# A change to a kernel

A Trainium2 kernel in raw Bass. Each change is traced through the code before it is run; then its result is given, and at the end why.

## The inputs

From the reference program:

~~~python
D_MODEL = 2048
BATCH = 1
SEQ = 256
DEPTH = 1
N_MIXERS = 2
N_HEADS = 16
HEAD_DIM = 128
N_KV_GROUPS = 4
HEADS_PER_GROUP = N_HEADS // N_KV_GROUPS
CMP_BLOCK = 32
CMP_STRIDE = 16
CMP_HIDDEN = 2 * HEAD_DIM
SEL_BLOCK = 64
SEL_TOPK = 16
WINDOW = 512
Q_BLOCK = 128
N_GATES = 3
KV_WIDTH = N_KV_GROUPS * HEAD_DIM
NSA_IN_COLS = N_HEADS * HEAD_DIM + 6 * KV_WIDTH + N_GATES * N_HEADS
REL_BUCKETS = 32
REL_MAX_DIST = 128
SSM_GROUP = 16
SSM_GROUPS = D_MODEL // SSM_GROUP
SSM_STATE = 64
D_FF = ((8 * D_MODEL + 2) // 3 + 255) // 256 * 256
N_NSA_LAYERS = (DEPTH + N_MIXERS - 1) // N_MIXERS
N_S5_LAYERS = DEPTH // N_MIXERS
RMS_EPS = 1e-6
NEG_INF = -1e30
FORCE_SCORE = 1e9
MIX_WIDTH = D_MODEL
BLOCK = 128
EPS = 1e-6
SWA_HEADS = 16
SWA_KV_HEADS = 2
SWA_HEAD_DIM = 64
SWA_GROUP = SWA_HEADS // SWA_KV_HEADS
WINDOW_2 = 128
MLA_HEADS = 8
MLA_Q_RANK = 384
MLA_KV_RANK = 128
MLA_NOPE_DIM = 128
MLA_ROPE_DIM = 64
MLA_V_DIM = 128
MLA_QK_DIM = MLA_NOPE_DIM + MLA_ROPE_DIM
def setup_inputs(seed=0):
    out = dict(first_inputs(seed))
    for name, value in second_inputs(seed + 1).items():
        if name != "x":
            out[name + "_2"] = value
    return out
def setup_inputs(seed=0):
    import zlib
    import numpy as np
    out = dict(_drawn_inputs(seed))
    spreads = {}
    factors = {'mix_norm_g': 7.388,
     'ffn_norm_g': 4.024,
     'final_norm_g': 2.806,
     'cmp_pos_k': 8.0,
     'b_mod_2': 3.729,
     'attn_norm_g_2': 8.0,
     'swa_sinks_2': 45.867,
     'rel_bias_2': 3.033,
     'mla_q_norm_g_2': 8.0,
     'mla_kv_norm_g_2': 8.0,
     'mlp_norm_g_2': 6.159,
     'final_norm_g_2': 7.775}
    for name, (base, spread) in spreads.items():
        noise = np.random.default_rng([zlib.crc32(name.encode()), seed]).standard_normal(out[name].shape)
        drawn = base * np.exp(spread * noise) if base else spread * noise
        out[name] = __import__('jax').numpy.asarray(drawn.astype(out[name].dtype))
    for name, factor in factors.items():
        out[name] = (out[name] * factor).astype(out[name].dtype)
    return out
~~~

## The kernel

This version passes the check below. Parts that the changes do not touch are left out, as marked.

~~~python
import math
from collections import deque
import numpy as np
import concourse.bass as bass
from concourse import mybir
F32 = mybir.dt.float32
F32R = mybir.dt.float32r
ALU = mybir.AluOpType
ACT = mybir.ActivationFunctionType
AX_X = mybir.AxisListType.X
S = 256
D = 2048
# ... lines 13 to 57 left out
class Plan:
# ... lines 59 to 63 left out
    def slab(self, kind, arg, w, row0, kts, c0, ncol, groups, x, per=None, base=0, cols=None):
# ... lines 65 to 91 left out
    def uses(self, unit, *banks):
        for b in banks:
            self.bank_turn[unit, b] = self.bank_count[b]
            self.bank_count[b] += 1
    def put(self, *unit):
        self.order.append(unit)
# ... lines 98 to 101 left out
def make_plan():
    P = Plan()
    slab, queue, put = P.slab, P.queue, P.put
# ... lines 105 to 140 left out
    ffn1, P.down1_end = [], []
# ... lines 142 to 150 left out
        P.down1z_up = len(P.parts)
# ... lines 152 to 182 left out
    ffn2, P.down2_end = [], []
# ... lines 184 to 196 left out
    P.chunk_at, P.laid = {}, {}
    for n, (s, k, nk, _) in enumerate(P.chunks):
        P.chunk_at[n] = P.laid.get(s["w"], 0)
        P.laid[s["w"]] = P.chunk_at[n] + 128 * nk * s["nc"]
    P.nsa_end, P.out1_end, P.ffn1_end, P.in2_end, P.out2_end = nsa_end, out1_end, ffn1_end, in2_end, out2_end
    count, xt, wide, feat, seen = [0, 0], 0, 0, 0, set()
# ... lines 203 to 219 left out
    st = dict(split=0, cursor=0, rate=1, due=0.0, parts=0, held=[], owed=0, gemv=0.0, credit=0.0)
# ... lines 221 to 252 left out
    def step():
        u = side.popleft()
        if u is None:
            return
        if callable(u):
            u()
        else:
            unit(*u)
# ... lines 261 to 284 left out
    def ahead(s, k):
        if s["arg"] >= 2:
            return KT
        step = k // 4 * 2 + s["arg"]
        if step < 2:
            return (4 + k, 8 + k // 2)[step]
        return 11 + (step - 2) * 2 + (k % 4 >= 2)
    def x_ready(s, k):
# ... lines 293 to 305 left out
        elif x in ("h2", "h3", "h5"):
            while have[x] <= k:
                step()
    def row_half(s, h):
        put("half", s["i"], h)
# ... lines 311 to 315 left out
        put("ones", n, P.bank_count[7])
    def finish_by_halves(s):
        which = {"down1z": "h4", "out2": "h6", "down2z": None}[s["kind"]]
        row_half(s, 0)
# ... lines 320 to 325 stand in the diff
                P.uses(("xturn", which, 12), 4, 5)
# ... lines 327 to 336 stand in the diff
        idle(6)
        unit("rowcast", 2 if which == "h4" else 3)
        idle(6)
        st["owed"] = 2
    def finish_slab(s):
        kind, m0 = s["kind"], s["arg"]
# ... lines 343 to 346 left out
        if kind == "silu" and s["hid"] == 0:
            while have["row"] < 1:
                step()
# ... lines 350 to 370 left out
        elif kind == "down2z":
# ... lines 372 to 374 left out
        for kk in range(a, z):
            part_of[n, kk] = (u, a, z)
    P.part_of = part_of
# ... lines 378 to 399 left out
        for kk in range(nk):
# ... lines 401 to 464 left out
    P.split_no, P.put_no = {}, {}
# ... lines 466 to 468 left out
    P.hl_free = hl_free
# ... lines 470 to 542 left out
    for m0 in range(0, KT, 4):
# ... lines 544 to 567 left out
class Waits:
    def __init__(self, e):
        self.e, self.seen = e, {}
    def wait_ge(self, sem, v):
        if v > self.seen.get(sem.num, 0):
            self.seen[sem.num] = v
            self.e.wait_ge(sem, v)
def build(nc, A, out):
    P = make_plan()
# ... lines 577 to 580 left out
    slab_end = {}
    for n, (s, k, nk, last) in enumerate(CHUNKS):
        slab_end[s["i"]] = part_end[n]
    at = [BASE]
    def sem(name):
        return nc.alloc_semaphore(name)
    def sb(name, shape, dt=F32, offset=None):
        size = int(np.prod(shape[1:])) * 4
        if offset is None:
            offset = at[0]
            at[0] += (size + 31) // 32 * 32
        return nc.alloc_sbuf_tensor_at("m_" + name, shape, dt, offset=offset)
# ... lines 593 to 612 left out
    relb = sb("relb", [33, 16])
    stat = sb("stat", [128, 3, 6, 4])
    cst = sb("cst", [128, 4, 32])
    rstdc = sb("rstdc", [128, 2])
# ... lines 617 to 623 stand in the diff
    R16b = sb("R16b", [16, 384])
    at[0] = (at[0] + 63) // 64 * 64
    big_at = at[0]
    xT = sb("xT", [128, KT, S])
    X = sb("X", [128, 2, D], offset=big_at)
# ... lines 629 to 638 left out
        return sb(name, shape, dt, offset=U + int(kb * KB))
# ... lines 640 to 669 left out
    GROW = un("GROW", [128, D], 64)
    JUNK = un("JUNK", [128, 512], 72)
    GATED = un("GATED", [128, 2, 512], 72)
# ... lines 673 to 693 left out
    YROW = un("YROW", [128, 2, D], 48)
    JUNK2 = sb("JUNK2", [128, 512], offset=acc_at + 6 * KB)
    JUNK3 = un("JUNK3", [128, 512], 20)
    GROW2 = sb("GROW2", [128, D], offset=acc_at)
    region = [nc.alloc_psum_tensor(f"region{i}", [128, 2, 512], F32) for i in range(2)]
    bank = {i: nc.alloc_psum_tensor(f"bank{i}", [128, 512], F32) for i in range(4, 8)}
# ... lines 700 to 705 left out
    l_x = [sem(f"l_x{i}") for i in range(5)]
    l_ident, l_gain, l_consts, l_tabs, l_w2 = [sem(n) for n in ("l_ident", "l_gain", "l_consts", "l_tabs", "l_w2")]
    l_raw = [sem(f"l_raw{i}") for i in range(NRAW)]
    l_table = [sem("l_tableA"), sem("l_tableB")]
    l_biasA, l_biasB, l_rope, l_out = sem("l_biasA"), sem("l_biasB"), sem("l_rope"), sem("l_out")
# ... lines 711 to 717 stand in the diff
        "p_kcc", "p_vcc", "p_cscore", "p_cturn", "p_scores", "p_turn", "p_values", "p_vrows", "p_latent", "p_xturn", "p_row")]
    b_out = {b: sem(f"b_out{b}") for b in range(4, 8)}
    r_out = [sem("r_out0"), sem("r_out1")]
    a_h1, a_hi, a_right, a_cact, a_cexp, a_exp, a_hsplit, a_h3, a_silu, a_hid = [sem(n) for n in (
        "a_h1", "a_hi", "a_right", "a_cact", "a_cexp", "a_exp", "a_hsplit", "a_h3", "a_silu", "a_hid")]
    a_std, a_norm, a_sumsq, a_final, a_lat, a_vb, a_q, a_put, a_store = [sem(n) for n in (
        "a_std", "a_norm", "a_sumsq", "a_final", "a_lat", "a_vb", "a_q", "a_put", "a_store")]
    v_set, v_h1, v_feat, v_scaled, v_lo, v_x, v_mod, v_rstd, v_vzero, v_pc0, v_cmp, v_cp = [sem(n) for n in (
        "v_set", "v_h1", "v_feat", "v_scaled", "v_lo", "v_x", "v_mod", "v_rstd", "v_vzero", "v_pc0", "v_cmp", "v_cp")]
    v_nm, v_sk, v_step, v_p, v_hsplit, v_h3, v_hid, v_hidlo, v_ht, v_norm, v_gained, v_stat, v_spread = [sem(n) for n in (
        "v_nm", "v_sk", "v_step", "v_p", "v_hsplit", "v_h3", "v_hid", "v_hidlo", "v_ht", "v_norm", "v_gained", "v_stat", "v_spread")]
    v_gates, v_sinks, v_latlo, v_rope, v_gmul, v_yg, v_store = [sem(n) for n in (
        "v_gates", "v_sinks", "v_latlo", "v_rope", "v_gmul", "v_yg", "v_store")]
    a_zhi, a_cright, a_gelu, v_zlo = [sem(n) for n in ("a_zhi", "a_cright", "a_gelu", "v_zlo")]
    v_z = sem("v_z")
    a_rowsq = sem("a_rowsq")
    v_warm, p_warm = sem("v_warm"), sem("p_warm")
    a_gl, a_gates, v_gsum, v_hidv = [sem(n) for n in ("a_gl", "a_gates", "v_gsum", "v_hidv")]
    o_zero = sem("o_zero")
    free_sem = {0: r_out[0], 1: r_out[1], "x": v_x}
    def halves(s):
        return [region[s["reg"]][:, b, :] for b in range(2)]
    def left(s):
        return region[s["reg"]][:, :, 0:S]
    def right(s):
        return region[s["reg"]][:, :, S:2 * S]
# ... lines 744 to 756 left out
    def name_slab(kind, arg=0):
        return next(s for s in SLABS if s["kind"] == kind and s["arg"] == arg)
    def freed(kind, arg=0):
        s = name_slab(kind, arg)
        return free_sem[s["free"][0]], s["free"][1]
    def ready(kind, arg=0):
# ... lines 763 to 772 left out
    def tensor_program(e):
# ... lines 774 to 784 left out
        def bank_empty(unit, b):
            w.wait_ge(b_out[b], turn_no(unit, b))
# ... lines 787 to 826 left out
        def half_of_part(s, u, a, z, k, turn, fin):
            tiles = [tile_of(s, k + kk) for kk in range(a, z)]
# ... lines 829 to 832 left out
            for i, (xh, _) in enumerate(tiles):
                for _, c, b, off, width in s["groups"]:
                    stop = fin and turn == 1 and i == z - a - 1
                    if pairs:
                        mm = e.matmul(region[s["reg"]][:, b, :], hi[:, i, c:c + 128],
                                      both[:, k + a + i, :, :].rearrange("p a s -> p (a s)"), start=k + a + i == 0, stop=stop,
                                      skip_group_check=True)
                    else:
                        mm = e.matmul(region[s["reg"]][:, b, 0:S], lo[:, i, c:c + 128], xh, start=False, stop=stop,
# ... lines 842 to 848 stand in the diff
                w.wait_ge(a_hi, u + 1)
                w.wait_ge(v_lo, u + 1)
            if s["kind"] == "cmp":
                if k + kk == 0:
                    w.wait_ge(v_zlo, s["arg"] + 1)
                    bank_empty(("cmp", s["arg"]), 4)
            elif k + kk == 0 and s["i"] >= 2:
                before, value = SLABS[s["i"] - 2]["free"]
                w.wait_ge(free_sem[before], value)
            kx, x = k + kk, s["x"]
            if s["groups"] is WIDE and s["by_part"]:
                if (kk - a) % 2:
                    half_of_part(s, u, a, z, k, (kk - a) // 2, last and z == nk)
                return
            xh, xl = tile_of(s, kx)
            wh, wl = [t[:, 0:(z - a) * s["nc"]].rearrange("p (k n) -> p k n", k=z - a)[:, kk - a, :] for t in (WHI[u % 4], WLO[u % 4])]
            by_halves = s["tail"] and k + 4 * s["tail"] >= s["kts"]
            opened = set()
            for g, (kind, c, b, off, width) in enumerate(s["groups"]):
                if by_halves and g != half:
                    continue
                start = k + kk == 0 and b not in opened
                opened.add(b)
                fin = last and kk == nk - 1
                if kind == "c":
                    for i, wv in enumerate((wh, wl)):
                        mm = e.matmul(bank[4][0:120, 0:256], ZHL[s["arg"]][:, kx, :, :].rearrange("p a s -> p (a s)"), wv, start=start and i == 0,
                                      stop=fin and i == 1, skip_group_check=True)
                    continue
                if kind == "s":
# ... lines 879 to 884 stand in the diff
                    e.matmul(o, wh[:, c:c + 128], both, start=start, stop=fin, skip_group_check=True)
                    mm = e.matmul(o[:, 0:S], wl[:, c:c + 128], xh, start=False, stop=fin, skip_group_check=True)
                    continue
                for i, (wv, xv) in enumerate(((wh, xh), (wh, xl), (wl, xh))):
                    if kind == "f":
                        lhs, rhs = wv[:, c:c + 128], xv
                    elif kind[0] == "t":
                        lhs, rhs = xv[:, 128 * int(kind[1]):128 * int(kind[1]) + 128], wv[:, c:c + width]
                    else:
# ... lines 894 to 900 stand in the diff
                mm.then_inc(p_part, 1)
        def scores(i):
            w.wait_ge(b_out[4], turn_no(("scores", i), 4))
# ... lines 904 to 910 left out
            elif i < 24:
# ... lines 912 to 915 left out
                for blk, o, n in ((0, 0, 128), (1, 128, 256)):
                    for par in range(2):
                        rows = slice(64 * par, 64 * par + 64)
# ... lines 919 to 942 left out
        def values(i):
# ... lines 944 to 956 left out
            elif i < 24:
                w.wait_ge(b_out[5], filled(("vrows",), 5))
                w.wait_ge(b_out[6], filled(("turn", i, 1), 6))
                for k, c in ((0, 0), (1, 128)):
                    for par in range(2):
                        out_rows = slice(64 * par, 64 * par + 64)
                        ins = e.matmul(o[out_rows, c:S], Vpad2[:, (i - 16) // 4, par, k, out_rows], pt[:, par, 2 * c:S + c],
# ... lines 964 to 975 left out
        def rows_turned(which, m0, halves=(0, 1)):
            src = XG if which == "h4" else X
            for h in halves:
                w.wait_ge(*quarter(which, m0, h))
            bank_empty(("xturn", which, m0), 4)
            bank_empty(("xturn", which, m0), 5)
            for i in range(4):
                for h in halves:
                    m = m0 + i
                    tp = e.transpose(bank[4 + i // 2][:, S * (i % 2) + 128 * h:S * (i % 2) + 128 * h + 128],
                                     src[:, h, 128 * m:128 * m + 128], ident[:, :])
            if 1 in halves:
                tp.then_inc(p_xturn, 1)
        for name, *arg in ORDER:
            if name == "mm":
                weights(*arg)
            elif name == "scores":
                scores(*arg)
            elif name == "turn":
# ... lines 995 to 997 left out
            elif name == "ones":
                n, turn_of_bank = arg
                w.wait_ge(b_out[7], turn_of_bank)
                for _ in range(n):
# ... lines 1002 to 1007 stand in the diff
                which, m0, h = arg
                rows_turned(which, m0, (h,))
            elif name == "rowcast":
                r, = arg
                bank_empty(("rowcast", r), 6)
# ... lines 1013 to 1016 left out
            elif name == "toep":
                bank_empty(("toep",), 5)
                bank_empty(("toep",), 7)
# ... lines 1020 to 1024 left out
            elif name == "gates":
                w.wait_ge(*freed("gl"))
                bank_empty(("gates",), 5)
                e.transpose(bank[5][:, 0:96], glT[0:96, 0:128], ident[0:96, 0:96])
                e.transpose(bank[5][:, 96:192], glT[0:96, 128:256], ident[0:96, 0:96]).then_inc(p_gates, 1)
            elif name == "cmpturn":
                kv, = arg
                bank_empty(("cmpturn", kv), 4)
# ... lines 1033 to 1036 left out
            elif name == "kcc":
                w.wait_ge(l_w2, 32)
                w.wait_ge(a_gelu, 2)
                bank_empty(("kcc",), 4)
# ... lines 1041 to 1081 left out
    def quarter(which, m0, h):
# ... lines 1083 to 1089 left out
    def hid_buffers_free(w, s):
        h = s["hid"]
        if h < 12:
            w.wait_ge(p_part, P.out1_end)
        elif h < 22:
            w.wait_ge(p_part, P.down1_end[0])
        elif h < 34:
            w.wait_ge(p_part, P.out2_end)
        else:
            w.wait_ge(p_part, P.down2_end[0 if h < 44 else 1])
# ... lines 1100 to 1121 left out
    out_rows = out[0].rearrange("(t p) d -> p t d", p=128)
    def scalar_program(e):
# ... lines 1124 to 1130 left out
        def evac(s):
            kind, reg, out_sem = s["kind"], halves(s), r_out[s["reg"]]
            if kind[:3] in ("out", "dow"):
                return
            w.wait_ge(p_part, slab_end[s["i"]])
            if kind in ("vs", "vw"):
# ... lines 1137 to 1141 left out
                e.activation(dst[:, 1, :], reg[1][:, :], ACT.Copy, scale=rstdc[:, 1:2]).then_inc(out_sem, 1)
            elif kind == "gl":
                e.activation(glT[0:96, :], reg[0][0:96, S:2 * S], ACT.Copy).then_inc(a_gl, 1)
            elif kind in ("kc", "vc", "ks", "kw", "q", "qa"):
                if kind in ("ks", "kw"):
                    w.wait_ge(l_table[0], 16)
                elif kind == "q":
                    w.wait_ge(p_part, slab_end["cmp1"])
# ... lines 1150 to 1168 left out
            elif kind == "ka":
# ... lines 1170 to 1173 left out
                e.activation(vT2[:, :], reg[0][:, S:2 * S], ACT.Copy).then_inc(out_sem, 1)
            elif kind == "cq":
                for m in range(2):
                    e.activation(CQH[:, m, :], reg[0][:, S * m:S * m + S], ACT.Copy, scale=gq[:, m:m + 1])
                e.activation(CSQ[:, 0:2, :], two(reg[0]), ACT.Square).then_inc(a_lat, 1)
# ... lines 1179 to 1196 left out
        for u in ORDER:
# ... lines 1198 to 1264 left out
            elif name == "cmpend":
                kv, = arg
                w.wait_ge(p_part, slab_end[f"cmp{kv}"])
# ... lines 1268 to 1303 left out
            elif name == "turn":
# ... lines 1305 to 1310 left out
                elif i < 16:
                    w.wait_ge(p_part, slab_end["cmp1"])
                e.activation(pt[:, br, :], bank[6][:, 0:384], ACT.Copy).then_inc(b_out[6], 1)
            elif name == "out":
                i, = arg
                w.wait_ge(p_values, i + 1)
                if i in P.put_no:
                    w.wait_ge(p_part, P.hl_free(*head_tile(i)))
# ... lines 1319 to 1322 left out
            elif name == "hsplit":
                x, k, n = arg
                w.wait_ge(b_out[7], filled(("values", k + n - 1 + (16 if x == "h5" else 0)), 7))
                w.wait_ge(p_part, P.hl_free(x, k))
                src = qT if x == "h2" else qaT
                e.activation(HI[:, k:k + n, :], src[:, k:k + n, :], ACT.Copy).then_inc(a_hsplit, 1)
            elif name in ("xturn", "turnout"):
                which, m0 = arg
                w.wait_ge(p_xturn, turned_no(which, m0))
# ... lines 1332 to 1339 left out
                else:
                    if which == "h6":
                        w.wait_ge(p_values, 32)
                    w.wait_ge(v_gates, 1 if which == "h4" else 2)
# ... lines 1344 to 1355 left out
            elif name in ("sumsq", "sqhalf"):
# ... lines 1357 to 1364 left out
                else:
                    w.wait_ge(p_part, P.down2_end[1])
                for h in hs:
                    w.wait_ge(v_x, name_slab(kind, m0)["x0"] + h + 1)
                    w.wait_ge(a_sumsq, {0: 0, 2: 24, 3: 32}[stage] + m0 // 2 + h)
                    e.activation(junk[:, :], X[:, h, 128 * m0:128 * m0 + 512], ACT.Square,
                                 accum_out=sums[:, stage, h, m0 // 4:m0 // 4 + 1]).then_inc(a_sumsq, 1)
            elif name in ("gained", "gainhalf"):
                m0, *hs = arg
                for h in hs or (0, 1):
                    w.wait_ge(v_x, name_slab("down1z", m0)["x0"] + h + 1)
                    w.wait_ge(a_sumsq, 8 + m0 + 2 * h)
                    e.activation(JUNK[:, :], X[:, h, 128 * m0:128 * m0 + 512], ACT.Square,
                                 accum_out=sums[:, 0, h, m0 // 4:m0 // 4 + 1]).then_inc(a_sumsq, 1)
                    w.wait_ge(a_sumsq, 9 + m0 + 2 * h)
                    w.wait_ge(v_gained, m0 // 2 + h + 1)
                    e.activation(JUNK[:, :], XG[:, h, 128 * m0:128 * m0 + 512], ACT.Square,
                                 accum_out=sums[:, 1, h, m0 // 4:m0 // 4 + 1]).then_inc(a_sumsq, 1)
            elif name == "stat":
                r, = arg
                w.wait_ge(v_stat, r)
# ... lines 1386 to 1388 left out
                elif r == 2:
                    e.activation(std2c[:, :], std2c[:, :], ACT.Sqrt, bias=eps2c[:, 0:1]).then_inc(a_std, 1)
                    root(stdc[:, :], total[:, 0, :], D).then_inc(a_std, 1)
                else:
                    root(stdc[:, :], total[:, 0, :], D).then_inc(a_std, 1)
            elif name == "final":
                m0, = arg
                w.wait_ge(v_rstd, 2)
                for h in range(2):
                    ins = e.activation(X[:, h, 128 * m0:128 * m0 + 512], XG[:, h, 128 * m0:128 * m0 + 512], ACT.Copy,
                                       scale=rstdc[:, h:h + 1])
                ins.then_inc(a_final, 1)
            elif name == "norm":
                x, m = arg
                w.wait_ge(v_ht, product_no(x, m))
                w.wait_ge(p_part, P.ffn1_end if x == "h4" else P.out2_end)
                sh = mod[:, m:m + 1] if x == "h4" else mod[:, 48 + m:49 + m]
# ... lines 1406 to 1411 stand in the diff
                root(stdc[:, h:h + 1], total[:, 0, h:h + 1], D).then_inc(a_std, 1)
            elif name == "store":
                h, = arg
# ... lines 1415 to 1423 stand in the diff
        e.memset(eps2c[:, :], EPS * EPS).then_inc(v_set, 1)
        e.memset(epsc[:, :], EPS).then_inc(v_set, 1)
        e.memset(eps192c[:, :], 192 * EPS)
# ... lines 1427 to 1429 left out
        n_step, n_gated = [0], [0]
        def step(ins):
            ins.then_inc(v_step, 1)
            n_step[0] += 1
        def stepped():
            w.wait_ge(v_step, n_step[0])
        def add_rows(s, hs):
            kind, reg = s["kind"], halves(s)
            c = slice(128 * s["arg"], 128 * s["arg"] + 512)
            if kind in ("out1", "down1", "down1z"):
                w.wait_ge(l_xrows, 16)
                w.wait_ge(a_sumsq, {"out1": 0, "down1": 8, "down1z": 8}[kind])
                w.wait_ge(p_xturn, {"out1": 0, "down1": 4, "down1z": 4}[kind])
                for h in hs:
                    e.tensor_tensor(X[:, h, c], reg[h][:, :], X[:, h, c], ALU.add).then_inc(v_x, 1)
            else:
# ... lines 1446 to 1449 left out
                else:
                    w.wait_ge(l_row[2], 16)
                    w.wait_ge(a_sumsq, 32)
                    w.wait_ge(p_xturn, 12)
                for h in hs:
                    e.tensor_tensor(GATED[:, h, :], reg[h][:, :], GROW[:, c], ALU.mult).then_inc(v_gmul, 1)
                for h in hs:
                    n_gated[0] += 1
                    w.wait_ge(v_gmul, n_gated[0])
                    e.tensor_tensor(X[:, h, c], GATED[:, h, :], X[:, h, c], ALU.add).then_inc(v_x, 1)
        def evac(s):
            kind, reg, out_sem = s["kind"], halves(s), r_out[s["reg"]]
            if kind in ("vs", "vw", "ka"):
                return
            w.wait_ge(p_part, slab_end[s["i"]])
            if kind == "gl":
                w.wait_ge(a_gl, 1)
                e.tensor_tensor(glT[0:96, :], reg[0][0:96, 0:S], glT[0:96, :], ALU.add).then_inc(out_sem, 1)
            if s["groups"] is WIDE:
                w.wait_ge(a_right, s["wide"])
            if kind in ("kc", "vc", "ks", "kw", "q"):
                dst = feat_tiles(s)
                e.tensor_tensor(dst, left(s), dst, ALU.add).then_inc(out_sem, 1)
            elif kind == "qa":
                dst = feat_tiles(s)
                e.scalar_tensor_tensor(dst, left(s), 0.125, dst, ALU.mult, ALU.add).then_inc(out_sem, 1)
            elif kind in ("out1", "down1", "down1z", "out2", "down2", "down2z"):
                add_rows(s, (0, 1))
            elif kind == "silu":
                h = s["hid"]
                sa = quarter_of(SA, h)
                e.tensor_tensor(sa, left(s), sa, ALU.add).then_inc(out_sem, 1)
                w.wait_ge(out_sem, s["free"][1])
                w.wait_ge(b_out[6], filled(("rowcast", 1), 6))
                e.tensor_tensor(sa, sa, by_token(rstd, 2), ALU.mult).then_inc(v_scaled, 1)
            elif kind == "glu":
                h = s["hid"]
                ht = quarter_of(HT, h)
                e.tensor_tensor(ht, left(s), ht, ALU.add).then_inc(out_sem, 1)
                w.wait_ge(out_sem, s["free"][1])
                e.tensor_tensor(ht, ht, by_token(rstd, 2), ALU.mult).then_inc(v_scaled, 1)
                w.wait_ge(v_scaled, 2 * h + 2)
                w.wait_ge(a_silu, h + 1)
                e.tensor_tensor(ht, ht, quarter_of(SA, h), ALU.mult).then_inc(v_hid, 1)
            elif kind == "relu":
                h = s["hid"]
                sa = quarter_of(SA, h)
                e.tensor_tensor(sa, left(s), sa, ALU.add).then_inc(out_sem, 1)
# ... lines 1498 to 1502 left out
                e.scalar_tensor_tensor(quarter_of(HT, h), sa, 0.0, sa, ALU.max, ALU.mult).then_inc(v_hid, 1)
            elif kind == "cq":
                for m in range(3):
                    w.wait_ge(a_lat, m // 2 + 1)
                    ins = e.scalar_tensor_tensor(CQL[:, m, :], reg[m // 2][:, S * (m % 2):S * (m % 2) + S], gq[:, m:m + 1],
                                                 CQH[:, m, :].bitcast(F32), ALU.mult, ALU.subtract)
                ins.then_inc(out_sem, 1)
            elif kind == "ukv":
# ... lines 1511 to 1514 left out
                e.tensor_tensor(knT[:, 2 * j:2 * j + 2, :], two(reg[0]), by_token(rstd, 2), ALU.mult).then_inc(out_sem, 1)
            elif kind == "ckv":
                w.wait_ge(a_lat, 3)
                e.scalar_tensor_tensor(CQL[:, 3, :], reg[0][:, 0:S], gkv[:, 0:1], CQH[:, 3, :].bitcast(F32),
                                       ALU.mult, ALU.subtract).then_inc(v_latlo, 1)
# ... lines 1520 to 1522 left out
                e.tensor_tensor(ropeU[0:64, :], reg[1][64:128, 0:S], sinT[64:128, :], ALU.mult).then_inc(out_sem, 1)
                w.wait_ge(out_sem, s["free"][1])
                e.tensor_tensor(KRpad[0:64, 0, :], ropeT[0:64, :], ropeU[0:64, :], ALU.add)
                e.tensor_tensor(KRpad[64:128, 1, :], ropeT[0:64, :], ropeU[0:64, :], ALU.add).then_inc(v_rope, 1)
            elif kind == "uq":
# ... lines 1528 to 1534 left out
                e.tensor_tensor(ropeU[:, :], reg[1][:, S:2 * S], sinT[:, :], ALU.mult).then_inc(out_sem, 1)
                w.wait_ge(out_sem, s["free"][1])
                e.tensor_tensor(qrT[:, j, :], ropeT[:, :], ropeU[:, :], ALU.add).then_inc(v_rope, 1)
        for u in ORDER:
            name, *arg = u
            if name == "h1":
# ... lines 1541 to 1544 left out
                for m in range(*XTILES[i]):
                    ins = e.scalar_tensor_tensor(LO[:, m, :], xT[:, m, :], g_mix[:, m:m + 1], HI[:, m, :].bitcast(F32),
                                                 ALU.mult, ALU.subtract)
                ins.then_inc(v_h1, 1)
            elif name == "split":
# ... lines 1550 to 1555 left out
                if u >= 4:
                    w.wait_ge(p_part, u - 3)
# ... lines 1558 to 1569 left out
            elif name == "half":
                s, h = SLABS[arg[0]], arg[1]
                if h == 0:
                    w.wait_ge(p_first, {"down1z": 1, "out2": 2, "down2z": 3}[s["kind"]])
                else:
                    w.wait_ge(p_part, slab_end[s["i"]])
                add_rows(s, (h,))
            elif name == "feat":
                s = SLABS[arg[0]]
                dst = feat_tiles(s)
                w.wait_ge(r_out[s["reg"]], s["free"][1])
                w.wait_ge(b_out[6], filled(("rowcast", 0), 6))
                e.scalar_tensor_tensor(dst, dst, 128.0 ** -0.5 if s["kind"] == "q" else 1.0, by_token(rstd, 2), ALU.mult,
                                       ALU.mult).then_inc(v_feat, 1)
# ... lines 1584 to 1603 left out
            elif name == "makez":
# ... lines 1605 to 1611 left out
                for g in range(4):
# ... lines 1613 to 1615 left out
                    ins = e.tensor_tensor(o, win, pos, ALU.add)
                ins.then_inc(v_z, 1)
            elif name == "gates":
# ... lines 1619 to 1622 left out
                e.tensor_tensor(gsum[:, :, :], halves_of[:, :, 1, :], gsum[:, :, :], ALU.add).then_inc(b_out[5], 1)
# ... lines 1624 to 1628 left out
            elif name == "cmpturn":
# ... lines 1630 to 1632 left out
                e.tensor_tensor(hidT[:, kv, :, :], block_sums(0), hidT[:, kv, :, :], ALU.add).then_inc(b_out[4], 1)
# ... lines 1634 to 1636 left out
            elif name == "vcc":
# ... lines 1638 to 1644 left out
                w.wait_ge(p_part, slab_end["cmp1"])
                e.memset(Pc[:, :, :, :], 0.0).then_inc(v_pc0, 1)
            elif name == "cscore":
# ... lines 1648 to 1656 left out
                for b in range(2):
                    src = bank[6][:, 60 * b:60 * b + 60].rearrange("p (h c) -> p h c", c=15)[:, :, 0:ncm[b]]
                    ins = e.tensor_tensor(pv[b], src, cv[b], ALU.add)
# ... lines 1660 to 1681 left out
                for b in range(2):
                    ins = e.tensor_tensor(pv[b], pv[b], spread(c4[:, 1, b, :], ncm[b]), ALU.mult)
                ins.then_inc(v_cp, 1)
            elif name == "soft1":
# ... lines 1686 to 1690 left out
                elif i < 16:
                    w.wait_ge(p_part, slab_end["cmp1"])
                else:
                    w.wait_ge(a_sumsq, 24)
# ... lines 1695 to 1722 left out
                e.tensor_scalar(stt[:, 1, some], stt[:, 0, some], -1.0, None, ALU.mult).then_inc(v_nm, 1)
                if 16 <= i < 24:
                    w.wait_ge(v_nm, i + 1)
                    e.tensor_tensor(stt[:, 4, :], stt[:, 1, :], SK[:, i - 16, :], ALU.add).then_inc(v_sk, 1)
# ... lines 1727 to 1750 left out
            elif name == "hsplit":
                x, k, n = arg
                w.wait_ge(b_out[7], filled(("values", k + n - 1 + (16 if x == "h5" else 0)), 7))
                w.wait_ge(p_part, P.hl_free(x, k))
# ... lines 1755 to 1758 left out
            elif name == "xturn":
                which, m0 = arg
                if which == "h3":
                    w.wait_ge(p_xturn, turned_no(which, m0))
                    for i in range(4):
                        m = m0 + i
                        w.wait_ge(a_h3, m0 + 2 * (i // 2) + 2)
                        ins = e.scalar_tensor_tensor(H3L[:, m, :], two(bank[4 + i // 2])[:, i % 2, :], g_ffn[:, m:m + 1],
                                                     H3H[:, m, :].bitcast(F32), ALU.mult, ALU.subtract)
                        if i % 2:
                            ins.then_inc(b_out[4 + i // 2], 1)
            elif name in ("gained", "gainhalf"):
                m0, *hs = arg
                w.wait_ge(l_row[0], 16)
                for h in hs or (0, 1):
                    c = slice(128 * m0, 128 * m0 + 512)
                    w.wait_ge(v_x, name_slab("down1z", m0)["x0"] + h + 1)
                    w.wait_ge(p_part, P.down1z_up)
                    e.tensor_tensor(XG[:, h, c], X[:, h, c], GROW[:, c], ALU.mult).then_inc(v_gained, 1)
            elif name in ("sumsq", "sqhalf"):
                stage, m0, *hs = arg
                if stage == 3:
                    c = slice(128 * m0, 128 * m0 + 512)
# ... lines 1782 to 1784 left out
                    for h in hs or (0, 1):
                        w.wait_ge(v_x, name_slab("down2z", m0)["x0"] + h + 1)
                        e.tensor_tensor(YROW[:, h, c], X[:, h, c], GROW2[:, c], ALU.mult).then_inc(v_yg, 1)
            elif name == "stat":
                r, = arg
                if r > 0:
# ... lines 1791 to 1803 stand in the diff
                    w.wait_ge(a_std, 3)
                    step(e.reciprocal(rstd2c[:, :], std2c[:, :]))
                    row = rstd2c
                elif r == 0:
# ... lines 1808 to 1811 left out
                else:
                    w.wait_ge(a_std, {1: 2, 3: 5}[r])
                    step(e.reciprocal(rstdc[:, :], stdc[:, :]))
                    row = rstdc
                stepped()
                for h in range(2):
                    e.tensor_scalar(std[:, 128 * h:128 * h + 128], ones[:, :], row[:, h:h + 1], None, ALU.mult).then_inc(v_spread, 1)
# ... lines 1819 to 1828 stand in the diff
                w.wait_ge(l_tabs, 64)
                for j in range(4):
                    ins = e.tensor_copy(SK[:, :, j], sinkr[:, j % 2:16:2])
                ins.then_inc(v_sinks, 1)
            elif name == "factors":
                i, = arg
                w.wait_ge(v_mod, 16 * (2, 5)[i])
                g, c, own = ((G1c, 16, g_att2), (G2c, 64, g_mlp2))[i]
                e.scalar_tensor_tensor(g[:, :], mod[:, c:c + 16], 1.0, own, ALU.add, ALU.mult).then_inc(v_gates, 1)
            elif name == "norm":
                x, m = arg
                base, sh = (0, 0) if x == "h4" else (16, 48)
                def low(k):
                    w.wait_ge(a_norm, base + k + 1)
                    e.scalar_tensor_tensor(LO[:, k, :], HT[k % 8 // 4][:, k % 4, :], mod[:, sh + k:sh + k + 1],
                                           HI[:, k, :].bitcast(F32), ALU.add, ALU.subtract).then_inc(v_norm, 1)
                if x == "h4":
                    w.wait_ge(a_hid, 22)
                    w.wait_ge(v_hidlo, 22)
                    w.wait_ge(p_part, P.ffn1_end)
                else:
                    w.wait_ge(p_part, P.out2_end)
# ... lines 1851 to 1854 left out
                if n:
# ... lines 1856 to 1866 left out
                    e.tensor_tensor(HT[first % 8 // 4][:, first % 4:first % 4 + n, :], XGT[:, first:first + n, :], root,
                                    ALU.mult).then_inc(v_ht, 1)
                if m > 0 and m != 2:
                    low(m - 1)
                if m == KT - 1:
                    low(m)
# ... lines 1873 to 1881 stand in the diff
        sk = A["swa_sinks_2"][0]
        w.wait_ge(l_x[3], 16)
        e.dma_start(ident[:, :], A["c_ident"]).then_inc(l_ident, 16)
        e.dma_start(OH[:, :], A["c_onehot"]).then_inc(l_tabs, 16)
# ... lines 1886 to 1894 left out
        for name, *arg in ORDER:
            if name == "table_out":
# ... lines 1897 to 1899 left out
                w.wait_ge(p_part, part_end[c - 1])
                e.dma_start(toep[t], (R16a, R16b)[t][:, :]).then_inc(l_table[t], 16)
            elif name == "table_in":
                i, c = arg
                w.wait_ge(l_table[0], 16)
                w.wait_ge(p_part, part_end[c - 1])
                e.dma_start(biasA[:, 4 * i:4 * i + 4, :], from_table(toep[0], 4 * i, 4)).then_inc(l_biasA, 16)
            elif name == "xload":
                w.wait_ge(a_h1, 5)
                w.wait_ge(v_h1, 5)
                e.dma_start(X[:, :, :], A["x_rows"]).then_inc(l_xrows, 16)
                e.dma_start(CROW[:, :], row_of(A["c_2"][0])).then_inc(l_crow, 16)
            elif name == "out" and arg == [15]:
                w.wait_ge(p_values, 16)
                e.dma_start(GROW[:, :], row_of(A["final_norm_g"][0])).then_inc(l_row[0], 16)
# ... lines 1915 to 1918 left out
            elif name == "out" and arg == [31]:
                w.wait_ge(p_values, 32)
                w.wait_ge(l_gate[0], 16)
                e.dma_start(GROW[:, :], row_of(gate_rows[0])).then_inc(l_row[1], 16)
            elif name == "rowcast" and arg == [3]:
                w.wait_ge(v_x, name_slab("out2", 12)["x0"] + 2)
                w.wait_ge(l_gate[1], 16)
                e.dma_start(GROW[:, :], row_of(gate_rows[1])).then_inc(l_row[2], 16)
                w.wait_ge(a_sumsq, 32)
                e.dma_start(GROW2[:, :], row_of(A["final_norm_g_2"][0])).then_inc(l_row[3], 16)
            elif name == "atload":
                w.wait_ge(p_part, P.ffn1_end)
# ... lines 1931 to 1945 left out
    def sync_program(e):
        w = Waits(e)
        for n, (what, index) in enumerate(P.loads):
# ... lines 1949 to 1961 left out
                cells = nk * s["nc"]
                src, dst = chunk_of(A[s["w"]], P.chunk_at[index], cells), raw[:, 0:cells]
            else:
# ... lines 1965 to 1981 stand in the diff
            tensor_program(e)
        @block.scalar
        def _(e):
# ... lines 1985 to 1996 left out
    P = make_plan()
# ... lines 1998 to 2035 left out
~~~

## The check

Each version is built for the chip and then run in the instruction-level simulator with its race detector on. The run must end, and the outputs must be finite and agree with the reference within bounds. A version can fail by a data race, a semaphore race, a deadlock, NaN or inf, wrong values, a read of memory that it has not written, or a refusal by the build. The simulator fills memory that was never written with NaN and refuses most reads of bytes that still belong to an earlier tile.

## Change 1, to the kernel above

~~~diff
--- before.py
+++ after.py
@@ -320,6 +320,17 @@
         if which is None:
             put("stat4", 0)
             put("store", 0)
+        if which is None:
+            for n, kk in st["held"]:
+                put("mmq", n, kk, 0)
+            put("tail", 0)
+            for n, kk in st["held"]:
+                put("mmq", n, kk, 1)
+            put("tail", 1)
+            st["held"].clear()
+            put("stat4", 1)
+            put("store", 1)
+            return
         for j, (n, kk) in enumerate(st["held"]):
             put("mm2", n, kk)
             if which and j == 2:
@@ -327,10 +338,6 @@
                 put("turnhalf", which, 12, 0)
         st["held"].clear()
         row_half(s, 1)
-        if which is None:
-            put("stat4", 1)
-            put("store", 1)
-            return
         idle(5)
         put("turnhalf", which, 12, 1)
         put("stat", 2 if which == "h4" else 3)
@@ -617,7 +624,7 @@
     stdc = sb("stdc", [128, 2])
     rstd2c = sb("rstd2c", [128, 2])
     std2c = sb("std2c", [128, 2])
-    sums = sb("sums", [128, 4, 2, 4])
+    sums = sb("sums", [128, 4, 2, 5])
     total = sb("total", [128, 2, 2])
     sumx = sb("sumx", [128, 2])
     spare = sb("spare", [128, 1])
@@ -711,7 +718,7 @@
     l_xrows, l_crow = sem("l_xrows"), sem("l_crow")
     l_row = [sem(n) for n in ("l_row_final", "l_row_out2", "l_row_down2", "l_row_final2")]
     l_gate = [sem("l_gate_out2"), sem("l_gate_down2")]
-    p_first = sem("p_first")
+    p_first, v_xtail, v_ytail = sem("p_first"), sem("v_xtail"), sem("v_ytail")
     p_part, p_toep, p_gates, p_cmpturn = [sem(n) for n in (
         "p_part", "p_toep", "p_gates", "p_cmpturn")]
     p_kcc, p_vcc, p_cscore, p_cturn, p_scores, p_turn, p_values, p_vrows, p_latent, p_xturn, p_row = [sem(n) for n in (
@@ -842,7 +849,7 @@
                                       skip_group_check=True)
             if turn == 1:
                 mm.then_inc(p_part, 1)
-        def weights(n, kk, half=0):
+        def weights(n, kk, half=0, quarter=None):
             s, k, nk, last = CHUNKS[n]
             u, a, z = P.part_of[n, kk]
             if kk == a and not s.get("by_part"):
@@ -879,6 +886,8 @@
                     mm = e.matmul(region[s["reg"]][0:96, 0, :], stacked(u, z - a)[:, kk - a, :, :],
                                   HL[:, kx, :, :].rearrange("p a s -> p (a s)"), start=start, stop=fin, skip_group_check=True)
                     continue
+                if quarter is not None:
+                    c, off, width = c + 256 * quarter, off + 256 * quarter, 256
                 o = region[s["reg"]][:, b, off:off + width]
                 if kind == "w":
                     both = (H3 if x == "h3" else HL)[:, kx, :, :].rearrange("p a s -> p (a s)")
@@ -894,7 +903,7 @@
                         lhs = xv[:, 128 * int(kind[1]):128 * int(kind[1]) + 128]
                         rhs = wv.rearrange("p (h c) -> p h c", h=2)[:, :, 128:256]
                     mm = e.matmul(o, lhs, rhs, start=start and i == 0, stop=fin and i == 2, skip_group_check=True)
-            if by_halves and half == 0:
+            if by_halves and half == 0 or quarter == 0:
                 if fin:
                     mm.then_inc(p_first, 1)
             elif kk == z - 1:
@@ -1002,6 +1011,8 @@
                     e.matmul(bank[7][:, 0:128], ones[:, :], ones[:, :], start=True, stop=True)
             elif name == "mm2":
                 weights(*arg, half=1)
+            elif name == "mmq":
+                weights(*arg[0:2], half=1, quarter=arg[2])
             elif name == "xturn":
                 rows_turned(*arg)
             elif name == "turnhalf":
@@ -1406,6 +1417,15 @@
                 e.activation(HI[:, m, :], HT[m % 8 // 4][:, m % 4, :], ACT.Identity, bias=sh).then_inc(a_norm, 1)
             elif name == "warm":
                 e.activation(spare[:, :], epsc[:, :], ACT.Sqrt)
+            elif name == "tail":
+                q, = arg
+                if q == 0:
+                    w.wait_ge(v_xtail, 1)
+                else:
+                    w.wait_ge(v_x, name_slab("down2z", 12)["x0"] + 2)
+                w.wait_ge(a_sumsq, 39 + q)
+                c = 1536 + 256 * q
+                e.activation(JUNK3[:, 0:256], X[:, 1, c:c + 256], ACT.Square, accum_out=sums[:, 3, 1, 3 + q:4 + q]).then_inc(a_sumsq, 1)
             elif name == "stat4":
                 h, = arg
                 w.wait_ge(v_stat, 4 + h)
@@ -1415,9 +1435,17 @@
                 w.wait_ge(v_rstd, 4 + h)
                 y = YROW[:, h, 1536:2048]
                 w.wait_ge(v_yg, 7 + h)
+                if h == 1:
+                    w.wait_ge(v_ytail, 1)
                 e.activation(y, y, ACT.Copy, scale=rstdc[:, h:h + 1]).then_inc(a_store, 1)
-                w.wait_ge(v_store, 3 * h + 2)
-                e.dma_start(out_rows[:, h, 512:1024], YROW[:, h, 512:1024]).then_inc(l_out, 16)
+                if h == 0:
+                    w.wait_ge(v_store, 2)
+                    e.dma_start(out_rows[:, 0, 512:1024], YROW[:, 0, 512:1024]).then_inc(l_out, 16)
+                else:
+                    w.wait_ge(v_store, 5)
+                    e.dma_start(out_rows[:, 1, 256:768], YROW[:, 1, 256:768]).then_inc(l_out, 16)
+                    w.wait_ge(v_store, 7)
+                    e.dma_start(out_rows[:, 1, 1280:1536], YROW[:, 1, 1280:1536]).then_inc(l_out, 16)
     def vector_program(e):
         w = Waits(e)
         e.memset(ones[:, :], 1.0).then_inc(v_set, 1)
@@ -1791,13 +1819,13 @@
                     w.wait_ge(a_sumsq, {1: 8, 2: 24, 3: 32}[r])
                 stage = {0: 0, 1: 0, 2: 0, 3: 2}[r]
                 if r == 2:
-                    step(e.tensor_reduce(total[:, :, :], sums[:, 0:2, :, :], AX_X, ALU.add))
+                    step(e.tensor_reduce(total[:, :, :], sums[:, 0:2, :, 0:4], AX_X, ALU.add))
                     stepped()
                     step(e.tensor_scalar(std2c[:, :], total[:, 0, :], EPS / D, None, ALU.mult))
                     stepped()
                     ins = e.scalar_tensor_tensor(std2c[:, :], total[:, 1, :], 1.0 / D, std2c[:, :], ALU.mult, ALU.add)
                 elif r > 0:
-                    ins = e.tensor_reduce(total[:, 0, :], sums[:, stage, :, :], AX_X, ALU.add)
+                    ins = e.tensor_reduce(total[:, 0, :], sums[:, stage, :, 0:4], AX_X, ALU.add)
                 if r > 0:
                     ins.then_inc(v_stat, 1)
                 if r == 2:
@@ -1819,10 +1847,26 @@
                 if r == 2:
                     w.wait_ge(a_std, 4)
                     e.reciprocal(rstdc[:, :], stdc[:, :]).then_inc(v_rstd, 1)
+            elif name == "tail":
+                q, = arg
+                c, own = slice(1536 + 256 * q, 1792 + 256 * q), slice(256 * q, 256 * q + 256)
+                if q == 0:
+                    w.wait_ge(p_first, 4)
+                else:
+                    w.wait_ge(p_part, slab_end[name_slab("down2z", 12)["i"]])
+                e.tensor_tensor(GATED[:, 1, own], region[name_slab("down2z", 12)["reg"]][:, 1, own], GROW[:, c], ALU.mult).then_inc(v_gmul, 1)
+                n_gated[0] += 1
+                w.wait_ge(v_gmul, n_gated[0])
+                e.tensor_tensor(X[:, 1, c], GATED[:, 1, own], X[:, 1, c], ALU.add).then_inc(v_x if q else v_xtail, 1)
+                if q == 0:
+                    w.wait_ge(v_xtail, 1)
+                else:
+                    w.wait_ge(v_x, name_slab("down2z", 12)["x0"] + 2)
+                e.tensor_tensor(YROW[:, 1, c], X[:, 1, c], GROW2[:, c], ALU.mult).then_inc(v_yg if q else v_ytail, 1)
             elif name == "stat4":
                 h, = arg
-                w.wait_ge(a_sumsq, {0: 39, 1: 40}[h])
-                e.tensor_reduce(total[:, 0, h:h + 1], sums[:, 3, h, :], AX_X, ALU.add).then_inc(v_stat, 1)
+                w.wait_ge(a_sumsq, {0: 39, 1: 41}[h])
+                e.tensor_reduce(total[:, 0, h:h + 1], sums[:, 3, h, 0:4 + h], AX_X, ALU.add).then_inc(v_stat, 1)
                 w.wait_ge(a_std, 6 + h)
                 e.reciprocal(rstdc[:, h:h + 1], stdc[:, h:h + 1]).then_inc(v_rstd, 1)
             elif name == "atload":
@@ -1873,9 +1917,9 @@
             elif name == "store":
                 h, = arg
                 w.wait_ge(v_rstd, 4 + h)
-                for m0 in (0, 4, 8):
-                    y = YROW[:, h, 128 * m0:128 * m0 + 512]
-                    w.wait_ge(v_yg, m0 // 2 + h + 1)
+                for a, z in ((0, 512), (512, 1024), (1024, 1536)) if h == 0 else ((0, 256), (256, 768), (768, 1280), (1280, 1536)):
+                    y = YROW[:, h, a:z]
+                    w.wait_ge(v_yg, 2 * ((z - 1) // 512) + h + 1)
                     e.tensor_scalar(y, y, rstdc[:, h:h + 1], None, ALU.mult).then_inc(v_store, 1)
     def gpsimd_program(e):
         w = Waits(e)
@@ -1965,17 +2009,21 @@
                 p, j = index
                 src, dst = A["w_mod_2"][16 * p + j], raw[:, :]
             e.dma_start(dst, src).then_inc(l_raw[n % NRAW], 16)
-        for h in range(2):
-            for i in (0, 2, 3):
-                if i == 3:
-                    w.wait_ge(a_store, h + 1)
-                else:
-                    w.wait_ge(v_store, 3 * h + i + 1)
-                c = slice(512 * i, 512 * i + 512)
-                e.dma_start(out_rows[:, h, c], YROW[:, h, c]).then_inc(l_out, 16)
+        w.wait_ge(v_store, 1)
+        e.dma_start(out_rows[:, 0, 0:512], YROW[:, 0, 0:512]).then_inc(l_out, 16)
+        w.wait_ge(v_store, 3)
+        e.dma_start(out_rows[:, 0, 1024:1536], YROW[:, 0, 1024:1536]).then_inc(l_out, 16)
+        w.wait_ge(a_store, 1)
+        e.dma_start(out_rows[:, 0, 1536:2048], YROW[:, 0, 1536:2048]).then_inc(l_out, 16)
+        w.wait_ge(v_store, 4)
+        e.dma_start(out_rows[:, 1, 0:256], YROW[:, 1, 0:256]).then_inc(l_out, 16)
+        w.wait_ge(a_store, 2)
+        e.dma_start(out_rows[:, 1, 1536:2048], YROW[:, 1, 1536:2048]).then_inc(l_out, 16)
+        w.wait_ge(v_store, 6)
+        e.dma_start(out_rows[:, 1, 768:1280], YROW[:, 1, 768:1280]).then_inc(l_out, 16)
         w.wait_ge(l_table[0], 16)
         w.wait_ge(l_table[1], 16)
-        w.wait_ge(l_out, 128)
+        w.wait_ge(l_out, 144)
     with nc.Block() as block:
         @block.tensor
         def _(e):
~~~

### Trace

1. The hunks, in order.
- `finish_by_halves`, `which is None`: the held tiles go out as `mmq` quarter 0, `tail 0`, `mmq` quarter 1, `tail 1`, then `stat4 1` and `store 1`. The old `row_half(s, 1)` path is gone for this slab.
- `sums` grows to 5 columns.
- New semaphores `v_xtail` and `v_ytail`.
- `weights` takes `quarter`, narrows `c`, `off` and `width` to 256, and increments `p_first` on quarter 0.
- `mmq` dispatch on the tensor engine.
- Scalar `tail`: squares of X into `JUNK3`, sums into `sums[:, 3, 1, 3+q]`.
- Scalar `store`: splits changed for h = 1, with one more DMA.
- Vector `stat`: reductions sliced to 0:4.
- Vector `tail`: PSUM read, GATED, X, YROW. `stat4` waits for 41.
- Vector `store`: four pieces for h = 1.
- Sync: six output DMAs, final wait 144.

2. Does the new order leave `p_part` correct? Quarter 0 takes the branch `if by_halves and half == 0 or quarter == 0`, so no `p_part` increment comes from it; only the `fin` tile increments `p_first`. Quarter 1 has half=1 and falls to `elif kk == z - 1`, one increment per part, as `mm2` gave. The slab end is therefore reached after the last quarter 1 tile. `p_first` was 3 for half 0 of `down2z`; quarter 0 makes it 4, matching `w.wait_ge(p_first, 4)`. The counts agree.

3. Do the quarter matmuls address the right data? For the second row half, `rhs = wv[:, c:c+width]` with c advanced by 0 or 256 and width 256, and o is `region[...][:, b, off:off+256]`. Both quarters together cover the 512 columns. `start` needs `k + kk == 0`, and held tiles lie in the tail of the contraction, so nothing clears the bits between quarters. Accumulation stays sound, since bits are kept per quadrant and column.

4. Sum-of-squares counts. Stage 3 waits `32 + m0 // 2 + h`: m0=0 gives 33 and 34 after its two, m0=4 gives 36, m0=8 gives 38, and m0=12 with h=0 gives 39. `tail 0` waits 39 and leaves 40; `tail 1` waits 40 and leaves 41. `stat4 1` waits 41 and reduces `0:5`: columns 0, 1, 2 from the earlier sweeps and 3, 4 from the tails. `stat4 0` reduces 0:4, all written. The printed other reductions use 0:4, so the unwritten column 4 is not read by them. JUNK3 is rewritten only after the preceding square has signalled.

5. X, GATED and YROW. `tail 0` adds columns 1536:1792 and signals `v_xtail`; both the scalar square and the YROW product wait for it. `tail 1` adds 1792:2048 and brings `v_x` to x0+2; both its readers wait for that. GATED[:, 1] was last read by the add for m0=8, whose `v_x` the vector program has already waited on before its YROW product. The omitted waits on `l_row[2]`, `a_sumsq` 32 and `p_xturn` 12 were made in `add_rows` for h=0 of the same slab, on the same engine. These close.

6. Stores. `v_yg` reaches 7 with h=0 and 8 with tail 1; the scalar waits for 8 and for `v_ytail` 1, so both quarters of YROW are in. For h=1 the vector pieces end at 256, 768, 1280, 1536, with waits 2, 4, 6, 6: each covers every 512 column block touched. `v_store` goes 1 to 3, then 4, 5, 6, 7. The DMAs take 4 for 0:256, 5 for 256:768, 6 for 768:1280 and 7 for 1280:1536. Nine DMAs give 9 × 16 = 144. All bytes of both rows go out once.

7. Space: `sums` goes from 128 to 160 bytes per partition, at most a 64-byte shift after rounding. `BASE` is left out; the growth is small.

8. Now the PSUM side of the overlap. Which bank does each party touch? The vector's `tail 0` reads `region[...][:, 1, own]` with own = 0:256. Each region is `[128, 2, 512]` F32, and 512 fp32 values are one 2 KiB bank, so index 1 is a single bank. Quarter 0 writes columns 0:256 of that bank and quarter 1 writes columns 256:512 of the same one, on all 128 partitions, hence all four quadrants.

9. Does anything hold quarter 1 until the vector has read quarter 0? The order is `mmq ... 0`, `tail 0`, `mmq ... 1`. The tensor program has an arm for `mmq` but the diff adds none for `tail`, and `weights` for these tiles waits on `a_hi` and `v_lo` at a part's first tile, both already met. No wait on `v_gmul` or `v_xtail` stands on the tensor engine. After the last quarter 0 matmul raises `p_first` to 4, the tensor engine goes straight on to the first held tile of quarter 1, while the vector wakes on that same increment and reads the bank.

10. Are disjoint columns enough? The Trainium skill's PSUM page says no: a TensorE write with a VectorE read in one bank and one 32-partition quadrant raises `PSUM_COLLISION` even at different addresses, and it tells authors to guard by bank and quadrant. The old split was safe here: half 0 read bank index 0 while half 1 was accumulated in bank index 1. The quarter split moves both parties into one bank.

11. Could timing separate them? Quarter 1 covers all held tiles, three matmuls each of 256 columns, issued directly behind the increment, and the vector's 256-column PSUM read starts in that stretch. Only the `tail 1` read is ordered, through `p_part`. The `tail 0` read has no order against the quarter 1 writes on any schedule.

12. Weighing: arithmetic, counts and stores agree, and no cyclic wait appears, so values alone would come out finite and right where collisions are ignored. The fault met first is the unordered vector read of region bank 1 against the quarter 1 matmul writes to that bank, which a race detector with bank granularity should report. The remaining doubt is whether it compares banks or only bytes. The forecast is a data race of the PSUM bank kind.

Verdict before the run: it fails with a data race (chance of passing: 14 in 100).

### Result

The version failed with a data race.

~~~text
PsumBankConflict: PSUM bank conflict (core 0): DVE READ(region1) and the earlier PE WRITE(region1) both use PSUM bank 3, partitions 0-31, and nothing orders them: the earlier instruction is PE instruction #11037 and engine DVE is only synchronized with PE instructions through #11013.
Prior Instruction I-13268 :  PE Matmult out=[dt.float32@region1_set+768:[[1024, 128], [1, 256]]] in=[dt.float32r@m_WLO1_93_set+768:[[1024, 128], [1, 256]], dt.float32r@m_HIDH_123_set+4992:[[6144, 128], [1, 128]]] start_tensor_calc=False stop_tensor_calc=True tile_size=(128, 128) tile_position=(0, 0)  update:S[p_part]++1
Current Instruction I-20630 : DVE TensorTensor wait:S[p_first]>=4 out=[dt.float32@m_GATED_135_set+512:[[1024, 128], [1, 256]]] in=[dt.float32@region1_set+512:[[1024, 128], [1, 256]], dt.float32@m_GROW_133_set+1536:[[2048, 128], [1, 256]]] op=AluOpType.mult  update:S[v_gmul]++1
~~~

## Trying a fix

Steps 9 and 10 found it: PE #11037, a quarter 1 matmul writing region1 offset 768 in bank 3, is unordered against the DVE `tail 0` read at offset 512, which covers PE only through #11013. Quarter 1 must wait for that read; `v_xtail` already follows it.

~~~diff
--- before.py
+++ after.py
@@ -1013,4 +1013,6 @@
                 weights(*arg, half=1)
             elif name == "mmq":
+                if arg[2]:
+                    w.wait_ge(v_xtail, 1)
                 weights(*arg[0:2], half=1, quarter=arg[2])
             elif name == "xturn":
~~~

`v_xtail` reaches 1 only after the add that follows the PSUM product, so quarter 1 writes come after that read; the `tail 1` read already waits for `p_part`. The `tail 0` square and gain product may still overlap quarter 1. No count changes. `tail 0` needs only `p_first` 4 and first-row work, so no cyclic wait is seen. The remaining risk is a second fault in the store pieces or in left-out lines. Chance of passing: 90 in 100.

The patched version passed the check.

The run confirms that the wait ends the race and that nothing else fails in the simulator; the patched version was not run on a chip. It cures the fault with slightly more order than needed: `v_xtail` follows the add as well as the product that reads PSUM, so quarter 1 loses its overlap with both. "first-row work" is too narrow: the `v_gmul` count that `tail 0` waits for also takes in second-row products of earlier slabs, and the forecast's reading of the order before it rests partly on left-out lines.

## Why change 1 failed

The Trainium skill's PSUM page decides this: TensorE and VectorE must be ordered per 2 KiB bank and 32-partition quadrant, even for disjoint columns. In the passing kernel `row_half(s, 1)` read this bank only after `p_part` reached `slab_end`.

On a chip, overlapping accesses would raise `PSUM_COLLISION`, with wrong data mostly read; the skill page settles that. Whether they overlap on a given run is not run.

The trace in hindsight. The forecast was right; steps 8 to 10, and the missing order that step 11 states, decided it. The timing in steps 9 and 11, that the vector wakes on the last quarter 0 increment and starts its read during quarter 1, is not shown: the plan puts `stat4 0` and `store 0` ahead of `tail 0` on the vector, and the message names as the earlier access the last quarter 1 matmul, the one with `stop_tensor_calc=True`. The race needs only the missing order. The recounts hold: `v_yg` waits 2, 4, 6, 6; `a_sumsq` 39 to 41; nine output DMAs giving 144; `sums` from 128 to 160 bytes. Step 9's list of waits in `weights` rests partly on left-out lines, but the message confirms that nothing orders the pair. The doubt in step 12, banks or only bytes, is settled: the two column ranges are disjoint, and the checker objects by bank. The patched version passed with the same counts and stores, which supports steps 2 and 4 to 6 in the simulator.

To carry over. When a matmul accumulation is split by columns so that VectorE or ScalarE can read one part early, check that the part still being written lies in another PSUM bank, or at least in other quadrants, or that its writes wait for the read; a semaphore for the finished columns alone does not order the later writes to that bank.
